# A change to a kernel

A Trainium2 kernel in Tile for eight cores. Each change is traced through the code before it is run; then its result is given, and at the end why.

## The inputs

From the reference program:

~~~python
D_MODEL = 2048
BATCH = 1
SEQ = 512
DEPTH = 1
DN_H = 8
DN_DK = 128
DN_DV = 128
DN_CHUNK = 64
CONV_K = 5
SWA_HQ = 8
SWA_HKV = 2
SWA_HD = 128
WINDOW = 128
BLOCK = 128
ROPE_DIM = SWA_HD // 4
ROPE_THETA = 500000.0
D_FF = 4 * D_MODEL
EPS = 1e-6
DN_QK = DN_H * DN_DK
DN_V = DN_H * DN_DV
DN_CONV_CH = 2 * DN_QK + DN_V
IN_SIZES = (DN_CONV_CH, DN_V, 2 * DN_H, 2 * DN_H, SWA_HQ * SWA_HD, 2 * SWA_HKV * SWA_HD, 2 * D_MODEL)
IN_WIDTH = DN_CONV_CH + DN_V + 4 * DN_H + SWA_HQ * SWA_HD + 2 * SWA_HKV * SWA_HD + 2 * D_MODEL
kernel_name = "hybrid_deltanet_swa_adaln_block"
_drawn_inputs = setup_float32
def setup_float32(seed: int = 0) -> dict:
    key = jax.random.key(0)
    ks = jax.random.split(key, 20)
    f32 = jnp.float32
    def dense(k, shape, fan_in):
        return jax.random.normal(k, shape, f32) * (fan_in ** -0.5)
    def gain(k, n):
        return 1.0 + 0.02 * jax.random.normal(k, (DEPTH, n), f32)
    x = jax.random.normal(ks[0], (BATCH, SEQ, D_MODEL), f32)
    c = jax.random.normal(ks[1], (BATCH, D_MODEL), f32)
    w_ada = dense(ks[2], (DEPTH, D_MODEL, 6 * D_MODEL), D_MODEL)
    b_ada = 0.02 * jax.random.normal(ks[3], (DEPTH, 6 * D_MODEL), f32)
    norm1_w = gain(ks[4], D_MODEL)
    w_in = dense(ks[5], (DEPTH, D_MODEL, IN_WIDTH), D_MODEL)
    conv_w = dense(ks[6], (DEPTH, CONV_K, DN_CONV_CH), CONV_K)
    dn_a_log = jnp.log(jax.random.uniform(ks[7], (DEPTH, 2, DN_H), f32, minval=1.0, maxval=16.0))
    dt = jnp.exp(jax.random.uniform(ks[8], (DEPTH, 2, DN_H), f32,
                                    minval=math.log(1e-3), maxval=math.log(1e-1)))
    dn_dt_bias = dt + jnp.log(-jnp.expm1(-dt))
    dn_out_norm_w = gain(ks[9], DN_DV)
    w_dn_proj = dense(ks[10], (DEPTH, DN_V, D_MODEL), DN_V)
    q_norm_w = gain(ks[11], SWA_HD)
    k_norm_w = gain(ks[12], SWA_HD)
    sink = jax.random.normal(ks[13], (DEPTH, SWA_HQ), f32)
    w_swa_proj = dense(ks[14], (DEPTH, SWA_HQ * SWA_HD, D_MODEL), SWA_HQ * SWA_HD)
    w_out = dense(ks[15], (DEPTH, D_MODEL, D_MODEL), D_MODEL)
    norm2_w = gain(ks[16], D_MODEL)
    w_mlp_in = dense(ks[17], (DEPTH, D_MODEL, D_FF), D_MODEL)
    w_mlp_out = dense(ks[18], (DEPTH, D_FF, D_MODEL), D_FF)
    return {"x": x, "c": c, "w_ada": w_ada, "b_ada": b_ada, "norm1_w": norm1_w, "w_in": w_in,
            "conv_w": conv_w, "dn_a_log": dn_a_log, "dn_dt_bias": dn_dt_bias,
            "dn_out_norm_w": dn_out_norm_w, "w_dn_proj": w_dn_proj, "q_norm_w": q_norm_w,
            "k_norm_w": k_norm_w, "sink": sink, "w_swa_proj": w_swa_proj, "w_out": w_out,
            "norm2_w": norm2_w, "w_mlp_in": w_mlp_in, "w_mlp_out": w_mlp_out}
def setup_float32(seed=0):
    import zlib
    import numpy as np
    out = dict(_drawn_inputs(seed))
    spreads = {}
    factors = {'norm1_w': 7.587,
     'dn_out_norm_w': 8.0,
     'q_norm_w': 8.0,
     'k_norm_w': 8.0,
     'sink': 8.0,
     'norm2_w': 15.571}
    for name, (base, spread) in spreads.items():
        noise = np.random.default_rng([zlib.crc32(name.encode()), seed]).standard_normal(out[name].shape)
        drawn = base * np.exp(spread * noise) if base else spread * noise
        out[name] = __import__('jax').numpy.asarray(drawn.astype(out[name].dtype))
    for name, factor in factors.items():
        out[name] = (out[name] * factor).astype(out[name].dtype)
    return out
def setup_inputs():
    return {k: jnp.asarray(v).astype(jnp.bfloat16) for k, v in setup_float32(0).items()}
~~~

## The kernel

This version passes the check below. Parts that the changes do not touch are left out, as marked.

~~~python
import numpy as np
import ml_dtypes
from concourse import bass, mybir
AF = mybir.ActivationFunctionType
ALU = mybir.AluOpType
AX = mybir.AxisListType
BF = mybir.dt.bfloat16
F32 = mybir.dt.float32
EPS = 1e-6
NC8 = ("core_a", "core_b", "hbm")
GROUPS = [list(range(8))]
DBG = None
SB = 206 * 1024
def input_shard_spec():
    return {
        "x": (None, NC8, None),
        "w_dn_proj": (None, None, NC8),
        "w_swa_proj": (None, None, NC8),
        "w_out": (None, None, NC8),
        "w_mlp_in": (None, None, NC8),
        "w_mlp_out": (None, None, NC8),
        "norm2_w": (None, NC8),
# ... lines 23 to 58 left out
    def pack(dd, dt):
        off, o, arrs = {}, 0, []
        for k, v in dd.items():
            off[k] = (o, v.shape[1])
            o += v.shape[1]
            arrs.append(v.astype(dt))
        return np.ascontiguousarray(np.concatenate(arrs, axis=1)), off
    return pack(cb, ml_dtypes.bfloat16), pack(cf, np.float32)
def kernel(tc, ins, outs):
    nc = tc.nc
    pid = nc.partition_id()
    V, S, G, T = nc.vector, nc.scalar, nc.gpsimd, nc.tensor
# ... lines 71 to 74 left out
    def dbg(name, ap):
        if DBG is not None:
            DBG(nc, name, ap)
    placed = []
    slots = {}
    uid = [0]
    def tl(shape, dt, name, s, e, bufs=1):
        n = int(np.prod(shape[1:])) * mybir.dt.size(dt)
        n = (n + 31) // 32 * 32
        uid[0] += 1
        if bufs > 1 and name in slots:
            offs, i = slots[name]
            slots[name][1] += 1
            return P.tile(shape, dt, name=f"{name}_{uid[0]}", offset=offs[i % bufs])
        offs = []
        for _ in range(bufs):
            busy = sorted((o, o + m) for o, m, s0, e0 in placed if not (e0 < s or e < s0))
            o = 0
            for lo, hi in busy:
                if o + n <= lo:
                    break
                o = max(o, hi)
            assert o + n <= SB, f"no room for {name}: {o + n}"
            placed.append((o, n, s, e))
            offs.append(o)
        if bufs > 1:
            slots[name] = [offs, 1]
        return P.tile(shape, dt, name=f"{name}_{uid[0]}", offset=offs[0])
    last = []
    def ld(out, in_, after=None, depth=2):
        i = nc.sync.dma_start(out=out, in_=in_)
        dep = after if after is not None else (last[-depth] if len(last) >= depth else None)
        if dep is not None:
            tc.add_manual_dep(i.ins, dep.ins.name,
                              mybir.DependencyInfo(mybir.DependencyClass.Sync, mybir.DependencyReason.DATA),
                              reason="load pacing")
        last.append(i)
        return i
    per = tc.sbuf_pool(name="per", bufs=1)
    psp = tc.psum_pool(name="psp", bufs=1)
    with per as P, psp as PP:
        NB = {"A": 2, "B": 2, "C": 2, "D": 1, "E": 1}
        cnt = [0]
        def ps(tag, shape, dt=F32):
            cnt[0] += 1
            return PP.tile(shape, dt, name=f"ps{cnt[0]}_{tag}", tag=tag, bufs=NB[tag])
        acts, loads = {}, {}
        SETS = {0: "silu_and_others", 1: "natural_log_exp_and_others", 2: "silu_and_others",
                3: "natural_log_exp_and_others", 4: "silu_and_others", 5: "natural_log_exp_and_others",
                6: "silu_and_others", 7: "natural_log_exp_and_others"}
        def act(ph, out, in_, f, **kw):
            if ph not in loads:
                loads[ph] = S.preload_act_table_set(SETS[ph])
                acts[ph] = []
            acts[ph].append(S.activation(out, in_, f, **kw))
        def order(a, b):
            tc.add_manual_dep(a.ins, b.ins.name,
                              mybir.DependencyInfo(mybir.DependencyClass.NoSync, mybir.DependencyReason.DATA),
                              reason="activation table phase")
        def after(a, b):
            tc.add_manual_dep(a.ins, b.ins.name,
                              mybir.DependencyInfo(mybir.DependencyClass.Sync, mybir.DependencyReason.DATA),
                              reason="load pacing")
        class Sends:
            def __init__(self, outs_, stream):
                self.cm = tc.collective(replica_groups=GROUPS, shared_outs=outs_, sems=len(outs_), stream=stream)
                self.cc = self.cm.__enter__()
                self.n = 0
            def ag(self, dst, src, pat="R p f -> S p R f"):
                sem = self.cc.sems[self.n]
                self.n += 1
                inc = self.cc.remote_dma_broadcast_einops(dst, src, remote_sem=sem,
                                                          **{"rearrange" if "(S" in pat.split("->")[0] else "repeat": pat})
                self.cc.wait_inc(sem, inc, acquire=[dst])
            def close(self):
                self.cm.__exit__(None, None, None)
# ... lines 151 to 157 left out
        S.dma_start(out=cb[:, 0:256], in_=cb_d[:, 0:256])
        S.dma_start(out=stage[0:16, :], in_=ins["c"][0].rearrange("(k p) -> k p", p=128))
# ... lines 160 to 162 left out
        for m in range(2):
            S.dma_start(out=stb[18 + 6 * m:24 + 6 * m, :],
                              in_=ins["b_ada"][0].rearrange("(j c) -> j c", j=6)[:, bass.ds(pid * 256 + m * 128, 128)])
        def CB(n, r=slice(None)):
            o, w = cbo[n]
            return cb[r, o:o + w]
        def CF(n, r=slice(None)):
            o, w = cfo[n]
            return cf[r, o:o + w]
        ident, identf = CB("ident"), CF("ident")
        epst = tl([128, 1], F32, "epst", 0, 9)
        V.memset(epst[:], EPS)
        wdn = tl([128, 8, 256], BF, "wdn", 2, 3)
        wsp = tl([128, 8, 256], BF, "wsp", 2, 3)
        wout = tl([128, 16, 256], BF, "wout", 2, 4)
        w1p = [tl([128, 2, 1024], BF, f"w1p{i}", 2 if i < 5 else 3, 5) for i in range(8)]
        vecA = tl([128, 16], F32, "vecA", 0, 9)
        vecB = tl([128, 30], F32, "vecB", 0, 9)
        vecC = tl([128, 16], F32, "vecC", 0, 9)
        csilu = tl([128, 16], BF, "csilu", 0, 4)
        tg = {(i, h): tl([128, 2, 128], BF, f"tg{i}{h}", 2, 3) for i in range(4) for h in range(2)}
        xTs = tl([128, 2, 4, 128], BF, "xTs", 1.5, 4)
        g1h = tl([128, 2], F32, "g1h", 2, 4)
        s2 = tl([128, 2], F32, "s2", 2, 4)
        g2b = tl([128, 256], F32, "g2b", 2, 6)
        sW = tl([128, 8], F32, "sW", 3, 5)
        YSW = tl([128, 8, 512], BF, "YSW", 2, 3)
        YDN = [tl([128, 8, 256], BF, f"YDN{h}", 2.2, 3) for h in range(2)]
        HS = [slice(1, 3), slice(0, 4, 3)]
# ... lines 192 to 198 left out
        for d in range(2):
            for t in (Xi[d], Vi[d]):
                G.tensor_copy(out=t[:], in_=ident.unsqueeze(1).to_broadcast([128, 4, 128]))
        xp = {}
        for s in range(3):
            xp[s] = tl([128, 516], BF, f"xp{s}", 0, 1.8)
            G.memset(xp[s][:, 0:2], 0.0)
            G.memset(xp[s][:, 514:516], 0.0)
        wa = {}
        def load_ada(j, **kw):
            wa[j] = tl([128, 16, 256], BF, "wa", 0, 4, bufs=2)
            src = w_ada[:, bass.ds(pid * 256 + j * 2048, 256)].rearrange("(k p) c -> p k c", p=128)
            for i in range(2):
                ld(wa[j][:, i * 8:(i + 1) * 8, :], src[:, i * 8:(i + 1) * 8, :], **kw)
        WBA = tl([128, 8, 2, 32], BF, "WBA", 0, 1)
        load_ada(0, depth=9)
        nc.sync.dma_start(out=stb[0:16, :], in_=ins["norm1_w"][0].rearrange("(k p) -> k p", p=128))
        nc.sync.dma_start(out=stb[16:18, :], in_=ins["norm2_w"][0].rearrange("(k p) -> k p", p=128))
        load_ada(1, depth=9)
        nc.sync.dma_start(out=wbas[:], in_=w_in[bass.ds(pid * 256, 256), 4096:4128].rearrange("(m p) c -> p m c", p=128))
        def load_win(tile, off, w, c0=0, **kw):
            return ld(tile[:, :, c0:c0 + w], w_in[:, bass.ds(off, w)].rearrange("(k p) c -> p k c", p=128), **kw)
        wk = tl([128, 16, 128], BF, "wk", 0, 1)
        wq = tl([128, 16, 128], BF, "wq", 0, 1.7)
        wv = tl([128, 16, 128], BF, "wv", 0, 1.7)
        wsw = tl([128, 16, 384], BF, "wsw", 0, 2.5)
        wz = tl([128, 16, 128], BF, "wz", 0, 2.5)
        wg = tl([128, 16, 512], BF, "wg", 0, 3)
        wkv_ = w_in[:, bass.ds(pid * 128 + 1024, 128)].rearrange("(k p) c -> p k c", p=128)
        ld(wk[:, 0:8, :], wkv_[:, 0:8, :], depth=9)
        for s in range(3):
            nc.sync.dma_start(out=stc[5 * s:5 + 5 * s, :],
# ... lines 231 to 239 left out
        pv = ps("D", [128, 16], BF)
        T.transpose(pv[:], stage[0:16, :], ident[0:16, 0:16])
        V.tensor_copy(out=vecA[:], in_=pv[:])
        pv = ps("E", [128, 30], BF)
        pvb = T.transpose(pv[:], stb[0:30, :], ident[0:30, 0:30])
        V.tensor_copy(out=vecB[:], in_=pv[:])
        def rsq(ph, out, in_, n, p=-0.5):
            act(ph, out, in_, AF.Ln, scale=1.0 / n, bias=epst[0:out.shape[0], :])
            act(ph, out, out, AF.Exp, scale=p)
        mhalf = tl([128, 1], F32, "mhalf", 0, 9)
        V.memset(mhalf[:], -0.5)
        def rsp(out, in_, n, f=1.0):
            V.tensor_scalar(out, in_, f / n, f * EPS, ALU.mult, ALU.add)
            G.tensor_tensor(out, out, mhalf[:].to_broadcast(list(out.shape)), ALU.pow)
        bmod = vecB[:, 18:30].rearrange("p (m j) -> p j m", m=2)
        gmm = [None]
        def gemv_steps(js, gp):
            for a, j in enumerate(js):
                for m in range(2):
                    for k in range(16):
                        gmm[0] = T.matmul(gp[:, a, m:m + 1], lhsT=wa[j][:, k, m * 128:(m + 1) * 128],
                                          rhs=csilu[:, k:k + 1], start=(k == 0), stop=(k == 15))
                        yield
        def gemv(js, tag):
            gp = ps(tag, [128, len(js), 2])
            for _ in gemv_steps(js, gp):
                pass
            return gp
# ... lines 268 to 272 left out
            pt = ps("C", [128, 8, 64], BF)
# ... lines 274 to 302 left out
        warm = ps("C", [128, 512])
        for i in range(5):
            wm = T.matmul(warm[:], lhsT=ident, rhs=wa[1][:, 14:16, :].rearrange("p a b -> p (a b)"),
                           start=True, stop=True)
            order(wm, pvb)
            order(wm, gml)
        s1 = tl([128, 8, 2], F32, "s1", 0, 1)
        V.scalar_tensor_tensor(s1[:], M1[:, :, 2:4], 1.0, vecB[:, 0:16].rearrange("p (r m) -> p r m", m=2),
                               ALU.add, ALU.mult)
        mods = []
        hT = tl([128, 16, 512], BF, "hT", 0, 3)
        def modulate(k0, k1):
            for k in range(k0, k1):
                dst, src = hT[:, k, :].rearrange("p (r t) -> p r t", r=8), hTp[k // 4][:, :, k % 4, :]
                sc_, sh_ = s1[:, k // 2, k % 2:k % 2 + 1], M1[:, k // 2, k % 2:k % 2 + 1]
                if k % 4 == 3:
                    S.activation(dst, src, AF.Identity, scale=sc_, bias=sh_)
                    continue
                i = V.tensor_scalar(dst, src, sc_, sh_, ALU.mult, ALU.add)
                if k >= 8:
                    order(i, dgl)
                mods.append(i)
        modulate(0, 8)
        gate = mods[0]
        pv = ps("E", [128, 16], BF)
        T.transpose(pv[:], stc[0:16, :], ident[0:16, 0:16])
        order(V.tensor_copy(out=vecC[:], in_=pv[:]), mods[5])
        dg = {}
        for s in (1, 0, 2):
            for j in range(5):
                dg[s, j] = tl([128, 128], BF, f"dg{s}{j}", 0, 1.8)
                i = (V if s == 1 else G).tensor_scalar(dg[s, j][:], ident, vecC[:, 5 * s + j:5 * s + j + 1], None, ALU.mult)
                if s == 1:
                    dgl = i
        modulate(8, 16)
        ld(cb[:, 256:768], cb_d[:, 256:768], after=gate)
        load_win(wq, pid * 128, 128, after=gate)
        ld(cf[:], cf_d[:], after=gate)
        ld(cb[:, 768:], cb_d[:, 768:], after=gate)
        kvh = (pid // 4) * 128
        nc.sync.dma_start(out=sinkb[:], in_=ins["sink"][:].broadcast_to([128, 1]))
        nc.sync.dma_start(out=qkw[:, 0, :], in_=ins["q_norm_w"][:].broadcast_to([128, 128]))
        nc.sync.dma_start(out=qkw[:, 1, :], in_=ins["k_norm_w"][:].broadcast_to([128, 128]))
        load_win(wsw, kvh + 5152, 128, 128)
        load_win(wsw, kvh + 5408, 128, 256)
        load_win(wv, pid * 128 + 2048, 128)
        load_win(wsw, pid * 128 + 4128, 128, 0)
        load_win(wz, pid * 128 + 3072, 128)
        load_win(wg, pid * 256 + 5664, 256, 0)
        load_win(wg, pid * 256 + 5664 + 2048, 256, 256)
        load_ada(2)
        load_ada(3)
        pmm = []
        def proj(wt, c0=0, steps=(), n=0):
            pp = ps("A", [128, 512])
            for k in range(16):
                rhs = hT[:, k, :]
                pmm[:] = [T.matmul(pp[:], lhsT=wt[:, k, c0:c0 + 128], rhs=rhs, start=(k == 0), stop=(k == 15))] + pmm
                for _ in zip(range(n), steps):
                    order(gmm[0], pmm[0])
            return pp
        def sm(name, dt=F32):
            return tl([128, 2, 4], dt, name, 1, 2.5)
        def sg_tmp():
            return tl([128, 4, 128], F32, "sgt", 1, 3, bufs=2)
        kpp = ps("A", [128, 512])
        pba = ps("D", [128, 4, 32])
        for k in range(16):
            kmm = T.matmul(kpp[:], lhsT=wk[:, k, :], rhs=hT[:, k, :], start=(k == 0), stop=(k == 15))
            for k_ in range(12, 16) if k == 15 else (k,) if k < 12 else ():
                for blk in range(4):
                    bam = T.matmul(pba[:, blk, :], lhsT=hT[:, k_, blk * 128:(blk + 1) * 128], rhs=WBA[:, k_ // 2, k_ % 2, :],
# ... lines 375 to 380 left out
        def dn_proj(s, wt):
            pp = kpp if wt is wk else proj(wt)
            if s == 1:
                V.tensor_copy(out=xp[s][:, 256:514], in_=pp[:, 254:512])
                xpc[0] = S.copy(out=xp[s][:, 2:256], in_=pp[:, 0:254])
            else:
                xpc[0] = S.copy(out=xp[s][:, 2:514], in_=pp[:])
        def dn_conv(s):
            pc = ps("A", [128, 4, 128])
            for blk in range(4):
                for j in range(5):
                    T.matmul(pc[:, blk, :], lhsT=xp[s][:, blk * 128 + j:blk * 128 + j + 128], rhs=dg[s, j][:],
                             start=(j == 0), stop=(j == 4))
            o = tl([128, 4, 128], BF, f"tok{s}", 1, 2.5)
            act(2 if s == 1 else 4, o[:], pc[:], AF.Silu)
            tok[s] = o
        spt = [tl([128, 4, 4], F32, f"spt{i}", 1, 2.5) for i in range(3)]
# ... lines 398 to 412 left out
        V.tensor_copy(out=gp2[:, 0], in_=g[:])
# ... lines 414 to 423 left out
        V.tensor_copy(out=Gc[:], in_=pg[:, 0])
# ... lines 425 to 430 left out
        RB, EA, EQ = [], [], []
        for d in range(2):
            rb = ps("B", [128, 4, 128])
# ... lines 434 to 440 left out
        def l2(s):
            for n in range(4):
                sqt = tl([128, 128], F32, "sqt", 1, 2, bufs=2)
                if s == 1:
                    l2i[0] = V.scalar_tensor_tensor(sqt[:], tok[s][:, n, :], 1.0, tok[s][:, n, :], ALU.mult, ALU.mult,
                                                    accum_out=ssn[:, s, n:n + 1])
                else:
                    S.activation(sqt[:], tok[s][:, n, :], AF.Square, accum_out=ssn[:, s, n:n + 1])
            if s == 1:
                rsq(3, ssn[:, s, :], ssn[:, s, :], 1.0)
            else:
                rsp(ssn[:, s, :], ssn[:, s, :], 1.0, 128.0)
        sci = [None]
        def scaled(name, src, col, eng, st=1.5, prev=None):
            o = tl([128, 4, 128], BF, name, st, 2.5)
            if eng is G:
                G.tensor_tensor(o[:], src[:], col.unsqueeze(2).to_broadcast([128, 4, 128]), ALU.mult)
            else:
                for n in range(4):
                    sci[0] = eng.tensor_scalar(o[:, n, :], src[:, n, :], col[:, n:n + 1], None, ALU.mult)
                    if prev is not None:
                        order(sci[0], prev)
            return o
        trl = [None]
        def transp(name, src, eng=None, st=1.5):
            o = tl([128, 4, 128], BF, name, st, 2.5)
            pt = ps("C", [128, 4, 128], BF)
            for n in range(4):
                trl[0] = T.transpose(pt[:, n, :], src[:, n, :], ident)
            (eng or S.copy)(out=o[:], in_=pt[:])
            return o
# ... lines 472 to 505 left out
        kkp = ps("C", [128, 4, 128])
# ... lines 507 to 509 left out
        A = []
# ... lines 511 to 523 left out
        def kv_block():
            KV = tl([128, 8, 256], BF, "KV", 1.5, 2.5)
# ... lines 526 to 555 left out
            pp = ps("A", [128, 256])
# ... lines 557 to 569 left out
        def halves(ap, l, h):
            return ap.rearrange("p n (k h b) -> p n k h b", h=2, b=1 << l)[:, :, :, h, :]
# ... lines 572 to 578 left out
                zp = ps("B", [128, 4, 64])
# ... lines 580 to 592 left out
                qp = ps("C", [128, 2, 4, 64])
# ... lines 594 to 607 left out
        def gates(h, steps=(), blocks=(2, 3, 0, 1), prev=None):
            for i in blocks:
                pp = ps("A", [128, 2, 128])
                for k in range(16):
                    gt_ = T.matmul(pp[:], lhsT=wg[:, k, i * 128:(i + 1) * 128],
                             rhs=hT[:, k, :].rearrange("p (b t) -> p b t", b=4)[:, HS[h], :],
                             start=(k == 0), stop=(k == 15))
                    if prev is not None:
                        order(gt_, prev)
                    for _ in zip(range(1), steps):
                        order(gmm[0], gt_)
                if h:
                    act(6, tg[i, h][:], pp[:], AF.Tanh, scale=0.5)
                    continue
                graw[i, h] = tl([128, 2, 128], F32, f"graw{i}{h}", 2.2, 2.8)
                grc.append(S.copy(out=graw[i, h][:], in_=pp[:]))
            for i in blocks if h == 0 else ():
                act(6, tg[i, h][:], graw[i, h][:], AF.Tanh, scale=0.5)
            return gt_
# ... lines 627 to 632 left out
        kqp = ps("B", [128, 4, 128])
# ... lines 634 to 641 left out
        pp = ps("A", [128, 4, 128])
# ... lines 643 to 647 left out
        S.copy(out=qraw[:], in_=pp[:])
# ... lines 649 to 653 left out
        V.tensor_copy(out=qT[:], in_=pt[:])
        nwT = []
        for d in range(2):
            wp = ps("B", [128, 4, 128])
# ... lines 658 to 660 left out
            S.mul(w[:], wp[:], -1.0)
            nwT.append(w)
        oT = [ps("C", [128, 2, 128]) for _ in range(2)]
        seen = set()
        St, Sb = [None, None], [None, None]
        left = {0: 3, 1: 4, 2: 4, 3: 3}
        def omm(n, lhsT, rhs):
            h, i = pos[n]
            left[n] -= 1
            T.matmul(oT[h][:, i, :], lhsT=lhsT, rhs=rhs, start=(h not in seen), stop=(left[n] == 0),
                     skip_group_check=True)
            seen.add(h)
        onw = tl([128, 1], F32, "onw", 2, 2.5)
        V.tensor_scalar(onw[:], vecC[:, 15:16], 1.0, None, ALU.mult)
        ydn = [tl([128, 2, 128], BF, f"ydn{h}", 2, 3) for h in range(2)]
        ylast = [None]
        for i in range(4):
            for d in range(2):
                n = i if d == 0 else 3 - i
                vp = ps("B", [128, 128])
                T.matmul(vp[:], lhsT=Vi[d][:, n, :], rhs=vb[d][:, n, :], start=True, stop=(i == 0))
                if i:
                    T.matmul(vp[:], lhsT=nwT[d][:, n, :], rhs=Sb[d][:], start=False, stop=True)
                vn = tl([128, 128], BF, f"vn{d}", 2.2, 2.5, bufs=2)
                S.copy(out=vn[:], in_=vp[:])
                if i < 3:
                    sp = ps("B", [128, 128])
# ... lines 688 to 691 left out
                if i < 3:
                    nb_ = tl([128, 128], BF, f"Sb{d}", 2.2, 2.5, bufs=2)
                    nf_ = tl([128, 128], F32, f"Sf{d}", 2.2, 2.5, bufs=2)
                    if i:
                        V.scalar_tensor_tensor(nb_[:], St[d][:], eGl[:, d, n:n + 1], sp[:], ALU.mult, ALU.add)
                        V.scalar_tensor_tensor(nf_[:], St[d][:], eGl[:, d, n:n + 1], sp[:], ALU.mult, ALU.add)
                    else:
                        V.tensor_copy(out=nb_[:], in_=sp[:])
                        V.tensor_copy(out=nf_[:], in_=sp[:])
                    St[d], Sb[d] = nf_, nb_
        zraw = tl([128, 512], F32, "zraw", 2, 2.2)
        zs = tl([128, 4, 128], F32, "zs", 2, 2.5)
        zf = zs[:].rearrange("p a b -> p (a b)")
        gpb = ps("E", [128, 2, 2])
        pz = proj(wz, 0, gemv_steps([2, 3], gpb), 4)
        S.copy(out=zraw[:], in_=pz[:])
        S.activation(zf, zraw[:], AF.Abs)
        act(5, zf, zf, AF.Exp, scale=-1.0)
        act(5, zf, zf, AF.Ln, bias=1.0)
        zm = tl([128, 512], F32, "zm", 2, 2.2)
        G.tensor_scalar(zm[:], zraw[:], 0.0, None, ALU.min)
        G.tensor_tensor(zf, zm[:], zf, ALU.subtract)
        act(5, zf, zf, AF.Exp)
        G.tensor_tensor(zf, zf, zraw[:], ALU.mult)
        modB = tl([128, 2, 2], F32, "modB", 2, 2.5)
        V.tensor_tensor(modB[:], gpb[:], bmod[:, 2:4, :], ALU.add)
        V.tensor_scalar(g1h[:], modB[:, 0, :], 0.5, None, ALU.mult)
        km.ag(M2[:], modB[:, 1, :])
        km.close()
        ya = Sends([YDN[0][:], YDN[1][:], YSW[:]], None)
        def dn_out(h):
            so = tl([128, 2, 128], BF, "so", 2.2, 2.5, bufs=2)
            S.activation(so[:], oT[h][:], AF.Square)
            pss = ps("B", [128, 256])
            T.matmul(pss[:], lhsT=CB("ones"), rhs=so[:].rearrange("p a b -> p (a b)"), start=True, stop=True)
            oz = tl([128, 2, 128], F32, "oz", 2.2, 2.5, bufs=2)
            V.scalar_tensor_tensor(oz[:], oT[h][:], onw[:], zs[:, HS[h], :], ALU.mult, ALU.mult)
            rso = tl([128, 2, 128], F32, "rso", 2.2, 2.5, bufs=2)
            rsq(5, rso[:].rearrange("p a b -> p (a b)"), pss[:], 128)
            ylast[0] = V.tensor_tensor(ydn[h][:], oz[:], rso[:], ALU.mult)
            ya.ag(YDN[h][:], ydn[h][:].rearrange("p a b -> p (a b)"))
        dn_out(0)
        dn_out(1)
# ... lines 735 to 737 left out
        order(V.tensor_copy(out=sinkf[:, 0:1], in_=sinkb[:]), l2k)
# ... lines 739 to 742 left out
        slot = {n: pos[n][0] * 2 + pos[n][1] for n in range(4)}
        prT = tl([128, 4, 3, 128], BF, "prT", 2.2, 2.5)
        prs = {}
        for tag, grp in (("E", (1,)), ("D", (2,)), ("E", (0, 3))):
            w = 384 if len(grp) == 1 else 256
            a, b = slot[grp[0]], slot[grp[-1]] + 1
            sc = ps(tag, [128, len(grp), w])
            for c, n in enumerate(grp):
                k0 = max(0, n - 1)
                for j in range(w // 128):
                    sj = sc[:, c, j * 128:(j + 1) * 128]
                    bj = (k0 + j - n + 1) * 128
                    if k0 + j != n:
                        order(T.matmul(sj, lhsT=ident, rhs=CB("band")[:, bj:bj + 128], start=True, stop=False), swmm)
                    T.matmul(sj, lhsT=qT[:, n, :], rhs=KVg[:, k0 + j, 0:128], start=(k0 + j == n), stop=True)
            V.tensor_reduce(st[:, 0, a:b], sc[:], AX.X, ALU.max)
            V.tensor_scalar(st[:, 1, a:b], st[:, 0, a:b], -scl, sinkf[:, 1:2], ALU.mult, ALU.min)
            pr = tl([128, len(grp), w], BF, f"pr{a}", 2.2, 2.5)
            for c, n in enumerate(grp):
                act(5, pr[:, c, :], sc[:, c, :], AF.Exp, scale=scl, bias=st[:, 1, a + c:a + c + 1],
                    accum_out=st[:, 2, a + c:a + c + 1])
                sxs.append(acts[5][-1])
            act(5, st[:, 3, a:b], st[:, 1, a:b], AF.Exp, bias=sinkf[:, 0:1])
            V.tensor_tensor(st[:, 4, a:b], st[:, 2, a:b], st[:, 3, a:b], ALU.add)
            V.reciprocal(st[:, 5, a:b], st[:, 4, a:b])
            for c, n in enumerate(grp):
                V.tensor_scalar(pr[:, c, :], pr[:, c, :], st[:, 5, a + c:a + c + 1], None, ALU.mult)
                prs[n] = pr[:, c, :]
        for tag, grp, w in (("D", (1, 2), 3), ("E", (0, 3), 2)):
            ptp = ps(tag, [128, 2, w, 128], BF)
            for c, n in enumerate(grp):
                for j in range(w):
                    T.transpose(ptp[:, c, j, :], prs[n][:, j * 128:(j + 1) * 128], ident)
            a = slot[grp[0]]
            V.tensor_copy(out=prT[:, a:a + 2, 0:w, :], in_=ptp[:])
        po = ps("D", [128, 4, 128])
        for n in (1, 2, 0, 3):
            k0, nk = max(0, n - 1), 3 if n in (1, 2) else 2
            for j in range(nk):
                T.matmul(po[:, slot[n], :], lhsT=KVg[:, k0 + j, 128:256], rhs=prT[:, slot[n], j, :],
                         start=(j == 0), stop=(j == nk - 1))
        yswc = S.copy(out=ysw[:].rearrange("p h i c -> p (h i) c"), in_=po[:])
        order(yswc, ylast[0])
        ya.ag(YSW[:], ysw[:].rearrange("p h a b -> p (h a b)"))
        ya.close()
        gates(0)
        order(sxs[1], grc[0])
        order(sxs[2], grc[1])
        ld(wsp[:], ins["w_swa_proj"][0].rearrange("(k p) c -> p k c", p=128))
        ld(wdn[:], ins["w_dn_proj"][0].rearrange("(k p) c -> p k c", p=128))
        load_ada(4)
        load_ada(5)
        w1v = ins["w_mlp_in"][0].rearrange("(k p) c -> p k c", p=128)
        for i in range(4):
            ld(w1p[i][:], w1v[:, i * 2:(i + 1) * 2, :], after=(ylast[0], ylast[0], yswc, yswc)[i])
        wov = ins["w_out"][0].rearrange("(k p) c -> p k c", p=128)
        def gt(name, a, b):
            return tl([128, 8, 512], BF, name, a, b)
        MG = [[tl([128, 8, 256], BF, f"MG{h}{m}", 3, 4) for m in range(2)] for h in range(2)]
        XW = [[tl([128, 8, (288, 256)[h]], BF, f"XW{h}{m}", 3, 5) for m in range(2)] for h in range(2)]
        for m in range(2):
            V.tensor_copy(out=XW[0][m][:, :, 256:257], in_=M2[:, :, m:m + 1])
        SSQ = [tl([8, 2, 256], BF, f"SSQ{h}", 3, 5) for h in range(2)]
        mx = Sends([MG[h][m][:] for h in range(2) for m in range(2)] +
                   [ap for h in range(2) for ap in (XW[h][0][:, :, 0:256], XW[h][1][:, :, 0:256], SSQ[h][:].rearrange("r i t -> r (i t)"))], "w")
        swp, mg, ppd, mgl = {}, {}, {}, [None]
        def branch(h, w, Y, tag):
            pp = ps(tag, [128, 2, 2, 128])
            for m in range(2):
                for r_ in range(8):
                    bmm[0] = T.matmul(pp[:, m].rearrange("p a b -> p (a b)"), lhsT=w[:, r_, m * 128:(m + 1) * 128],
                                      rhs=Y(r_), start=(r_ == 0), stop=(r_ == 7))
                    if bmm[1] is not None:
                        order(bmm[0], bmm[1])
            return pp
        def swa_side(h):
            pp = branch(h, wsp, lambda r_: YSW[:, r_, h * 256:(h + 1) * 256], "C")
            swp[h] = tl([128, 2, 2, 128], F32, f"swp{h}", 3, 3.2)
            for m in range(2):
                V.scalar_tensor_tensor(swp[h][:, m], tg[2 + m, h][:], 1.0, pp[:, m], ALU.add, ALU.mult)
            mg[h] = tl([128, 2, 2, 128], BF, f"mg{h}", 3, 3.2)
        def merge(h, m):
            tm = tl([128, 2, 128], F32, "tm", 3, 3.2, bufs=2)
            V.scalar_tensor_tensor(tm[:], tg[m, h][:], 1.0, ppd[h][:, m], ALU.add, ALU.mult)
            mgl[0] = V.tensor_tensor(mg[h][:, m], tm[:], swp[h][:, m], ALU.add)
            mx.ag(MG[h][m][:], mg[h][:, m].rearrange("p a b -> p (a b)"))
        bmm = [None, None]
        cs32 = tl([128, 16], F32, "cs32", 3, 3.2)
        V.tensor_copy(out=cs32[:], in_=csilu[:])
        gacc = tl([128, 2, 256], F32, "gacc", 3, 3.2)
        def gemv_v(k0, k1):
            for k in range(k0, k1):
                for a, j in enumerate((4, 5)):
                    if k == 0:
                        order(V.tensor_scalar(gacc[:, a, :], wa[j][:, k, :], cs32[:, k:k + 1], None, ALU.mult), kvi)
                    else:
                        V.scalar_tensor_tensor(gacc[:, a, :], wa[j][:, k, :], cs32[:, k:k + 1], gacc[:, a, :],
                                               ALU.mult, ALU.add)
        ppd[0] = branch(0, wdn, lambda r_: YDN[0][:, r_, :], "B")
        gemv_v(0, 6)
        bmm[1] = gates(1, (), (2, 3), bmm[0])
        swa_side(0)
        for i in range(2):
            ld(wout[:, i * 8:(i + 1) * 8, :], wov[:, i * 8:(i + 1) * 8, :], after=bmm[0])
        merge(0, 0)
        merge(0, 1)
        gemv_v(6, 16)
        ghl = tl([128, 2, 2, 256], BF, "ghl", 3, 3.2)
        V.tensor_copy(out=ghl[:, 0], in_=gacc[:])
        V.tensor_tensor(ghl[:, 1], gacc[:], ghl[:, 0], ALU.subtract)
        bmm[1] = gates(1, (), (0,), bmm[0])
        ppd[1] = branch(1, wdn, lambda r_: YDN[1][:, r_, :], "B")
        swa_side(1)
        merge(1, 0)
        glast = gates(1, (), (1,), bmm[0])
        merge(1, 1)
        gpc = ps("D", [128, 2, 2])
        for a in range(2):
            for m in range(2):
                for i in range(2):
                    order(T.matmul(gpc[:, a, m:m + 1], lhsT=ghl[:, i, a, m * 128:(m + 1) * 128], rhs=CB("ones")[:, 0:1],
                                   start=(i == 0), stop=(i == 1)), glast)
        modC = tl([128, 2, 2], F32, "modC", 3, 4)
        order(V.tensor_tensor(modC[:], gpc[:], bmod[:, 4:6, :], ALU.add), mgl[0])
        V.scalar_tensor_tensor(s2[:], modC[:, 0, :], 1.0, vecB[:, 16:18], ALU.add, ALU.mult)
        g2p = tl([128, 2, 2], BF, "g2p", 3, 4)
        V.tensor_copy(out=g2p[:, 0], in_=modC[:, 1, :])
        V.tensor_tensor(g2p[:, 1], modC[:, 1, :], g2p[:, 0], ALU.subtract)
        for i in range(4, 8):
            ld(w1p[i][:], w1v[:, i * 2:(i + 1) * 2, :])
        w2 = tl([128, 64, 256], BF, "w2", 3.2, 6)
        w2v = ins["w_mlp_out"][0].rearrange("(q p) c -> p q c", p=128)
        x1 = [tl([128, 2, 2, 128], F32, f"x1{h}", 4, 6) for h in range(2)]
        sig = []
        sqs = []
        def ssum(h, prev):
            pssq = ps("D", [1, 256])
            for m in range(2):
                order(T.matmul(pssq[:], lhsT=CB("ones")[:, 0:1], rhs=sqs[h][:, m].rearrange("p a b -> p (a b)"),
                               start=(m == 0), stop=(m == 1)), prev)
            ssr = tl([1, 2, 256], BF, f"ssr{h}", 4, 5)
            V.tensor_copy(out=ssr[:, 0], in_=pssq[:])
            V.tensor_tensor(ssr[:, 1], pssq[:], ssr[:, 0], ALU.subtract)
            mx.ag(SSQ[h][:].rearrange("r i t -> r (i t)"), ssr[:].rearrange("p i t -> p (i t)"), "R p f -> S (R p) f")
        for h in range(2):
            if h == 1:
                pgb = ps("C", [128, 256])
                for m in range(2):
                    for i in range(2):
                        order(T.matmul(pgb[:, m * 128:(m + 1) * 128], lhsT=g2p[:, i, m:m + 1].to_broadcast([128, 128]),
                                       rhs=ident, start=(i == 0), stop=(i == 1)), omm_)
                V.tensor_copy(out=g2b[:], in_=pgb[:])
            xw = tl([128, 2, 2, 128], BF, f"xw{h}", 4, 4)
            sq = tl([128, 2, 2, 128], BF, "sq", 4, 5, bufs=2)
            for m in range(2):
                po = ps("AB"[m], [128, 2, 128])
                for k in range(16):
                    mk, r_ = k // 8, k % 8
                    pre = omm_ if m and not k and not h else None
                    omm_ = T.matmul(po[:].rearrange("p a b -> p (a b)"), lhsT=wout[:, 2 * r_ + mk, m * 128:(m + 1) * 128],
                                    rhs=MG[h][mk][:, r_, :], start=(k == 0), stop=(k == 15))
                    if pre is not None:
                        order(omm_, pre)
                    if h and not m and k == 12:
                        ssum(0, omm_)
                V.scalar_tensor_tensor(x1[h][:, m], po[:], g1h[:, m:m + 1], xTs[:, m, HS[h], :], ALU.mult, ALU.add)
                S.activation(xw[:, m], x1[h][:, m], AF.Copy, scale=s2[:, m:m + 1])
                mx.ag(XW[h][m][:, :, 0:256], xw[:, m].rearrange("p a b -> p (a b)"))
            S.activation(sq[:], x1[h][:], AF.Square)
            sqs.append(sq)
        rs2 = tl([128, 2, 2], F32, "rs2", 4, 6)
        def sigma(h, after):
            sg = tl([128, 256], F32, f"sig{h}", 4, 5)
            psg = ps("D", [128, 256])
            for i in range(2):
                order(T.matmul(psg[:], lhsT=CB("ones", slice(0, 8)), rhs=SSQ[h][:, i, :], start=(i == 0), stop=(i == 1)), after)
            rsq(7, sg[:], psg[:], 2048, 0.5)
            sig.append(sg)
            pr2 = ps("E", [128, 2])
            for t in range(2):
                for i in range(2):
                    order(T.matmul(pr2[:, t:t + 1], lhsT=SSQ[h][:, i, t * 128:(t + 1) * 128],
                                   rhs=CB("ones", slice(0, 8))[:, 0:1], start=(i == 0), stop=(i == 1)), after)
            V.tensor_scalar(rs2[:, h, :], pr2[:], 1.0 / 2048, EPS, ALU.mult, ALU.add)
            V.reciprocal(rs2[:, h, :], rs2[:, h, :])
        U = {(h, q): gt(f"U{h}{q}", 5, 6) for h in range(2) for q in range(4)}
        mmq = {}
        us = None
        for h in range(2):
            for q in range(4):
                zt = tl([128, 2, 256], F32, "zt", 5, 5, bufs=2)
                for jj in range(2):
                    j = 2 * q + jj
                    w = (257, 256)[h]
                    acc = ps("AB"[jj], [128, w])
                    for k in range(16):
                        mk, r_ = k // 8, k % 8
                        mm = T.matmul(acc[:], lhsT=w1p[r_][:, mk, j * 128:(j + 1) * 128],
                                      rhs=XW[h][mk][:, r_, 0:w], start=(k == 0), stop=(k == 15))
                    if h == 0:
                        V.tensor_copy(out=sW[:, j:j + 1], in_=acc[:, 256:257])
                    if j == 0:
                        sigma(h, mm)
                        if h == 0:
                            ssum(1, mm)
                            mx.close()
                            for i in range(16):
                                ld(w2[:, i * 4:(i + 1) * 4, :], w2v[:, i * 4:(i + 1) * 4, :], **({"after": mm} if i < 2 else {}))
                    V.scalar_tensor_tensor(zt[:, jj, :], sig[h][:], sW[:, j:j + 1], acc[:, 0:256], ALU.mult, ALU.add)
                if h == 0:
                    mmq[q] = mm
                S.activation(zt[:], zt[:], AF.Relu)
                u = tl([128, 2, 256], BF, "u", 5, 6, bufs=3)
                S.activation(u[:], zt[:], AF.Square)
                if us is None:
                    us = Sends([U[h_, q_][:] for h_ in range(2) for q_ in range(4)], None)
                us.ag(U[h, q][:], u[:].rearrange("p a b -> p (a b)"))
        us.close()
        x1t = tl([128, 2, 2, 256], F32, "x1t", 5, 6)
        for h in range(2):
            px = ps("C", [128, 2, 2, 128])
            for m in range(2):
                for i in range(2):
                    order(T.transpose(px[:, i, m, :], x1[h][:, m, i, :], identf), mmq[h])
            V.tensor_copy(out=x1t[:, h].rearrange("p i (m c) -> p i m c", m=2), in_=px[:])
        tiles = [(0, 0, 0, 256), (0, 1, 0, 256), (1, 0, 0, 256), (1, 1, 0, 192), (1, 1, 192, 64)]
        of = [tl([128, 8, 256], BF, f"of{i}", 6, 6) for i in range(4)]
        fin = Sends([of[2 * h + i][:, :, c0:c0 + cw] for h, i, c0, cw in tiles], "w")
        st_ = []
        for e, (h, i, c0, cw) in enumerate(tiles):
            t = (1, 2, 0, 3)[2 * h + i]
            acc = ps("A", [128, cw])
            for q in range(4):
                for jj in range(2):
                    for r_ in range(8):
                        T.matmul(acc[:], lhsT=U[h, q][:, r_, jj * 256 + i * 128:jj * 256 + (i + 1) * 128],
                                 rhs=w2[:, r_ * 8 + 2 * q + jj, c0:c0 + cw],
                                 start=(q == 0 and jj == 0 and r_ == 0), stop=(q == 3 and jj == 1 and r_ == 7))
            o1 = tl([128, cw], F32, f"o1{cw}", 6, 6, bufs=2)
            o1i = V.scalar_tensor_tensor(o1[:], acc[:], rs2[:, h, i:i + 1], g2b[:, c0:c0 + cw], ALU.mult, ALU.mult)
            o2 = tl([128, cw], BF, f"o2{cw}", 6, 6, bufs=3)
            V.tensor_tensor(o2[:], o1[:], x1t[:, h, i, c0:c0 + cw], ALU.add)
            fin.ag(of[2 * h + i][:, :, c0:c0 + cw], o2[:])
            if c0 + cw == 256:
                st_.append((t, 2 * h + i))
            while st_ and e not in (2, 3):
                t_, f_ = st_.pop(0)
                si = nc.sync.dma_start(out=outs[0][0, t_ * 128:(t_ + 1) * 128, :], in_=of[f_][:].rearrange("p r c -> p (r c)"))
                if f_ == 2:
                    after(si, o1i)
        fin.close()
        for p_ in range(1, 8):
# ... lines 995 to 1000 left out
~~~

## The check

Each version is built for the chip and then run in the instruction-level simulator with its race detector on. The run must end, and the outputs must be finite and agree with the reference within bounds. A version can fail by a data race, a semaphore race, a deadlock, NaN or inf, wrong values, a read of memory that it has not written, or a refusal by the build. The simulator fills memory that was never written with NaN and refuses most reads of bytes that still belong to an earlier tile. Tile gives a tile its slot at its first write; tiles of one tag take their slots in the order in which the code first writes them, while other ready work may be reordered; a deadlock over slots is found when the kernel is built. The race detector takes semaphore waits and drains, with what follows from them, as order. Queue order serves between TensorE's matmuls and transposes, except in the row-tile case below; on another engine it does not order a compute instruction's write after an earlier compute instruction's read, whatever the distance. It also counts as data races, when nothing orders them, two engines on one PSUM bank and 32-partition quadrant, reads included; two matmuls from different row tiles of one tiling mode into one bank and quadrant; and two Pool instructions in which different Q7 cores both read or both write the same 16 partitions, the cores being counted from each operand's start partition. A wait on an engine's compute instruction covers its earlier compute instructions. Most reads of SBUF or PSUM bytes last written under another tensor's name are refused, padding included.

## Change 1, to the kernel above

~~~diff
--- before.py
+++ after.py
@@ -206,7 +206,7 @@
             G.memset(xp[s][:, 514:516], 0.0)
         wa = {}
         def load_ada(j, **kw):
-            wa[j] = tl([128, 16, 256], BF, "wa", 0, 4, bufs=2)
+            wa[j] = tl([128, 16, 256], BF, "wa", 0, 4, bufs=2) if j < 5 else tl([128, 16, 256], BF, "wa5", 4, 6)
             src = w_ada[:, bass.ds(pid * 256 + j * 2048, 256)].rearrange("(k p) c -> p k c", p=128)
             for i in range(2):
                 ld(wa[j][:, i * 8:(i + 1) * 8, :], src[:, i * 8:(i + 1) * 8, :], **kw)
@@ -350,8 +350,8 @@
         load_win(wz, pid * 128 + 3072, 128)
         load_win(wg, pid * 256 + 5664, 256, 0)
         load_win(wg, pid * 256 + 5664 + 2048, 256, 256)
-        load_ada(2)
         load_ada(3)
+        load_ada(4)
         pmm = []
         def proj(wt, c0=0, steps=(), n=0):
             pp = ps("A", [128, 512])
@@ -702,8 +702,8 @@
         zraw = tl([128, 512], F32, "zraw", 2, 2.2)
         zs = tl([128, 4, 128], F32, "zs", 2, 2.5)
         zf = zs[:].rearrange("p a b -> p (a b)")
-        gpb = ps("E", [128, 2, 2])
-        pz = proj(wz, 0, gemv_steps([2, 3], gpb), 4)
+        gpb = ps("E", [128, 1, 2])
+        pz = proj(wz, 0, gemv_steps([3], gpb), 2)
         S.copy(out=zraw[:], in_=pz[:])
         S.activation(zf, zraw[:], AF.Abs)
         act(5, zf, zf, AF.Exp, scale=-1.0)
@@ -713,10 +713,9 @@
         G.tensor_tensor(zf, zm[:], zf, ALU.subtract)
         act(5, zf, zf, AF.Exp)
         G.tensor_tensor(zf, zf, zraw[:], ALU.mult)
-        modB = tl([128, 2, 2], F32, "modB", 2, 2.5)
-        V.tensor_tensor(modB[:], gpb[:], bmod[:, 2:4, :], ALU.add)
-        V.tensor_scalar(g1h[:], modB[:, 0, :], 0.5, None, ALU.mult)
-        km.ag(M2[:], modB[:, 1, :])
+        modB = tl([128, 2], F32, "modB", 2, 2.5)
+        V.tensor_tensor(modB[:], gpb[:, 0], bmod[:, 3, :], ALU.add)
+        km.ag(M2[:], modB[:])
         km.close()
         ya = Sends([YDN[0][:], YDN[1][:], YSW[:]], None)
         def dn_out(h):
@@ -790,12 +789,14 @@
         order(sxs[2], grc[1])
         ld(wsp[:], ins["w_swa_proj"][0].rearrange("(k p) c -> p k c", p=128))
         ld(wdn[:], ins["w_dn_proj"][0].rearrange("(k p) c -> p k c", p=128))
-        load_ada(4)
-        load_ada(5)
+        load_ada(2)
         w1v = ins["w_mlp_in"][0].rearrange("(k p) c -> p k c", p=128)
         for i in range(4):
             ld(w1p[i][:], w1v[:, i * 2:(i + 1) * 2, :], after=(ylast[0], ylast[0], yswc, yswc)[i])
         wov = ins["w_out"][0].rearrange("(k p) c -> p k c", p=128)
+        for i in range(2):
+            ld(wout[:, i * 8:(i + 1) * 8, :], wov[:, i * 8:(i + 1) * 8, :])
+        ld(w1p[4][:], w1v[:, 8:10, :])
         def gt(name, a, b):
             return tl([128, 8, 512], BF, name, a, b)
         MG = [[tl([128, 8, 256], BF, f"MG{h}{m}", 3, 4) for m in range(2)] for h in range(2)]
@@ -827,12 +828,12 @@
             mgl[0] = V.tensor_tensor(mg[h][:, m], tm[:], swp[h][:, m], ALU.add)
             mx.ag(MG[h][m][:], mg[h][:, m].rearrange("p a b -> p (a b)"))
         bmm = [None, None]
-        cs32 = tl([128, 16], F32, "cs32", 3, 3.2)
+        cs32 = tl([128, 16], F32, "cs32", 3, 6)
         V.tensor_copy(out=cs32[:], in_=csilu[:])
         gacc = tl([128, 2, 256], F32, "gacc", 3, 3.2)
         def gemv_v(k0, k1):
             for k in range(k0, k1):
-                for a, j in enumerate((4, 5)):
+                for a, j in enumerate((4, 2)):
                     if k == 0:
                         order(V.tensor_scalar(gacc[:, a, :], wa[j][:, k, :], cs32[:, k:k + 1], None, ALU.mult), kvi)
                     else:
@@ -842,8 +843,6 @@
         gemv_v(0, 6)
         bmm[1] = gates(1, (), (2, 3), bmm[0])
         swa_side(0)
-        for i in range(2):
-            ld(wout[:, i * 8:(i + 1) * 8, :], wov[:, i * 8:(i + 1) * 8, :], after=bmm[0])
         merge(0, 0)
         merge(0, 1)
         gemv_v(6, 16)
@@ -863,18 +862,17 @@
                     order(T.matmul(gpc[:, a, m:m + 1], lhsT=ghl[:, i, a, m * 128:(m + 1) * 128], rhs=CB("ones")[:, 0:1],
                                    start=(i == 0), stop=(i == 1)), glast)
         modC = tl([128, 2, 2], F32, "modC", 3, 4)
-        order(V.tensor_tensor(modC[:], gpc[:], bmod[:, 4:6, :], ALU.add), mgl[0])
+        for a, j in enumerate((4, 2)):
+            order(V.tensor_tensor(modC[:, a, :], gpc[:, a, :], bmod[:, j, :], ALU.add), mgl[0])
+        V.tensor_scalar(g1h[:], modC[:, 1, :], 0.5, None, ALU.mult)
         V.scalar_tensor_tensor(s2[:], modC[:, 0, :], 1.0, vecB[:, 16:18], ALU.add, ALU.mult)
-        g2p = tl([128, 2, 2], BF, "g2p", 3, 4)
-        V.tensor_copy(out=g2p[:, 0], in_=modC[:, 1, :])
-        V.tensor_tensor(g2p[:, 1], modC[:, 1, :], g2p[:, 0], ALU.subtract)
-        for i in range(4, 8):
+        for i in range(5, 8):
             ld(w1p[i][:], w1v[:, i * 2:(i + 1) * 2, :])
         w2 = tl([128, 64, 256], BF, "w2", 3.2, 6)
         w2v = ins["w_mlp_out"][0].rearrange("(q p) c -> p q c", p=128)
         x1 = [tl([128, 2, 2, 128], F32, f"x1{h}", 4, 6) for h in range(2)]
         sig = []
-        sqs = []
+        sqs, xwi = [], []
         def ssum(h, prev):
             pssq = ps("D", [1, 256])
             for m in range(2):
@@ -885,13 +883,6 @@
             V.tensor_tensor(ssr[:, 1], pssq[:], ssr[:, 0], ALU.subtract)
             mx.ag(SSQ[h][:].rearrange("r i t -> r (i t)"), ssr[:].rearrange("p i t -> p (i t)"), "R p f -> S (R p) f")
         for h in range(2):
-            if h == 1:
-                pgb = ps("C", [128, 256])
-                for m in range(2):
-                    for i in range(2):
-                        order(T.matmul(pgb[:, m * 128:(m + 1) * 128], lhsT=g2p[:, i, m:m + 1].to_broadcast([128, 128]),
-                                       rhs=ident, start=(i == 0), stop=(i == 1)), omm_)
-                V.tensor_copy(out=g2b[:], in_=pgb[:])
             xw = tl([128, 2, 2, 128], BF, f"xw{h}", 4, 4)
             sq = tl([128, 2, 2, 128], BF, "sq", 4, 5, bufs=2)
             for m in range(2):
@@ -905,11 +896,21 @@
                         order(omm_, pre)
                     if h and not m and k == 12:
                         ssum(0, omm_)
-                V.scalar_tensor_tensor(x1[h][:, m], po[:], g1h[:, m:m + 1], xTs[:, m, HS[h], :], ALU.mult, ALU.add)
-                S.activation(xw[:, m], x1[h][:, m], AF.Copy, scale=s2[:, m:m + 1])
+                x1i = V.scalar_tensor_tensor(x1[h][:, m], po[:], g1h[:, m:m + 1], xTs[:, m, HS[h], :], ALU.mult, ALU.add)
+                xwi.append(S.activation(xw[:, m], x1[h][:, m], AF.Copy, scale=s2[:, m:m + 1]))
                 mx.ag(XW[h][m][:, :, 0:256], xw[:, m].rearrange("p a b -> p (a b)"))
             S.activation(sq[:], x1[h][:], AF.Square)
             sqs.append(sq)
+        load_ada(5, after=xwi[1])
+        gac5 = tl([128, 256], F32, "gac5", 4, 6)
+        for k in range(16):
+            if k == 0:
+                g5 = [V.tensor_scalar(gac5[:], wa[5][:, k, :], cs32[:, k:k + 1], None, ALU.mult)]
+            else:
+                g5.append(V.scalar_tensor_tensor(gac5[:], wa[5][:, k, :], cs32[:, k:k + 1], gac5[:], ALU.mult, ALU.add))
+        gh5 = tl([128, 2, 256], BF, "gh5", 4, 6)
+        V.tensor_copy(out=gh5[:, 0], in_=gac5[:])
+        V.tensor_tensor(gh5[:, 1], gac5[:], gh5[:, 0], ALU.subtract)
         rs2 = tl([128, 2, 2], F32, "rs2", 4, 6)
         def sigma(h, after):
             sg = tl([128, 256], F32, f"sig{h}", 4, 5)
@@ -948,9 +949,10 @@
                             mx.close()
                             for i in range(16):
                                 ld(w2[:, i * 4:(i + 1) * 4, :], w2v[:, i * 4:(i + 1) * 4, :], **({"after": mm} if i < 2 else {}))
-                    V.scalar_tensor_tensor(zt[:, jj, :], sig[h][:], sW[:, j:j + 1], acc[:, 0:256], ALU.mult, ALU.add)
-                if h == 0:
-                    mmq[q] = mm
+                    zti = V.scalar_tensor_tensor(zt[:, jj, :], sig[h][:], sW[:, j:j + 1], acc[:, 0:256], ALU.mult, ALU.add)
+                    if h:
+                        order(g5[2 * j], zti)
+                mmq[h, q] = mm
                 S.activation(zt[:], zt[:], AF.Relu)
                 u = tl([128, 2, 256], BF, "u", 5, 6, bufs=3)
                 S.activation(u[:], zt[:], AF.Square)
@@ -958,13 +960,32 @@
                     us = Sends([U[h_, q_][:] for h_ in range(2) for q_ in range(4)], None)
                 us.ag(U[h, q][:], u[:].rearrange("p a b -> p (a b)"))
         us.close()
-        x1t = tl([128, 2, 2, 256], F32, "x1t", 5, 6)
+        x1t = tl([128, 2, 2, 256], BF, "x1t", 5, 6)
         for h in range(2):
-            px = ps("C", [128, 2, 2, 128])
+            xb = tl([128, 2, 2, 128], BF, "xb", 5, 6, bufs=2)
+            S.copy(out=xb[:], in_=x1[h][:])
+            px = ps("C", [128, 2, 2, 128], BF)
             for m in range(2):
                 for i in range(2):
-                    order(T.transpose(px[:, i, m, :], x1[h][:, m, i, :], identf), mmq[h])
+                    order(T.transpose(px[:, i, m, :], xb[:, m, i, :], ident), mmq[1, 3])
             V.tensor_copy(out=x1t[:, h].rearrange("p i (m c) -> p i m c", m=2), in_=px[:])
+        g5m, pgm5 = [], []
+        gp5 = ps("C", [128, 2])
+        for m in range(2):
+            for i in range(2):
+                g5m.append(T.matmul(gp5[:, m:m + 1], lhsT=gh5[:, i, m * 128:(m + 1) * 128], rhs=CB("ones")[:, 0:1],
+                               start=(i == 0), stop=(i == 1)))
+        mod5 = tl([128, 2], F32, "mod5", 5, 6)
+        V.tensor_tensor(mod5[:], gp5[:], bmod[:, 5, :], ALU.add)
+        g2p = tl([128, 2, 2], BF, "g2p", 5, 6)
+        V.tensor_copy(out=g2p[:, 0], in_=mod5[:])
+        V.tensor_tensor(g2p[:, 1], mod5[:], g2p[:, 0], ALU.subtract)
+        pgb = ps("C", [128, 256])
+        for m in range(2):
+            for i in range(2):
+                pgm5.append(T.matmul(pgb[:, m * 128:(m + 1) * 128], lhsT=g2p[:, i, m:m + 1].to_broadcast([128, 128]),
+                               rhs=ident, start=(i == 0), stop=(i == 1)))
+        V.tensor_copy(out=g2b[:], in_=pgb[:])
         tiles = [(0, 0, 0, 256), (0, 1, 0, 256), (1, 0, 0, 256), (1, 1, 0, 192), (1, 1, 192, 64)]
         of = [tl([128, 8, 256], BF, f"of{i}", 6, 6) for i in range(4)]
         fin = Sends([of[2 * h + i][:, :, c0:c0 + cw] for h, i, c0, cw in tiles], "w")
@@ -975,9 +996,11 @@
             for q in range(4):
                 for jj in range(2):
                     for r_ in range(8):
-                        T.matmul(acc[:], lhsT=U[h, q][:, r_, jj * 256 + i * 128:jj * 256 + (i + 1) * 128],
+                        om_ = T.matmul(acc[:], lhsT=U[h, q][:, r_, jj * 256 + i * 128:jj * 256 + (i + 1) * 128],
                                  rhs=w2[:, r_ * 8 + 2 * q + jj, c0:c0 + cw],
                                  start=(q == 0 and jj == 0 and r_ == 0), stop=(q == 3 and jj == 1 and r_ == 7))
+                        for x_ in (g5m if (e, q, jj, r_) == (0, 1, 1, 0) else pgm5 if (e, q, jj, r_) == (0, 2, 1, 0) else ()):
+                            order(x_, om_)
             o1 = tl([128, cw], F32, f"o1{cw}", 6, 6, bufs=2)
             o1i = V.scalar_tensor_tensor(o1[:], acc[:], rs2[:, h, i:i + 1], g2b[:, c0:c0 + cw], ALU.mult, ALU.mult)
             o2 = tl([128, cw], BF, f"o2{cw}", 6, 6, bufs=3)
~~~

### Trace

1. The hunks, in order.
 - `load_ada`: j < 5 keeps the two `wa` slots; j = 5 gets its own 8 KiB tile `wa5`, phases 4 to 6.
 - Early loads become 3, 4 instead of 2, 3.
 - `gpb` shrinks to [128,1,2] (tag E); the gemv runs for [3], 2 steps per trip.
 - `modB` becomes [128,2] and feeds `M2`; `g1h` moves away.
 - Late loads: `load_ada(2)`; `wout` and `w1p[4]` move up.
 - `cs32` lives to 6; `gemv_v` takes (4, 2); the old `wout` load goes.
 - `modC` is written in two parts, `g1h` comes from it, `g2p` goes; the w1p loop starts at 5.
 - `xwi` is added and the early `pgb` removed.
 - `load_ada(5)`, `gac5`, `gh5` are added; `zti` orders `g5`; `mmq` is rekeyed.
 - `x1t` and its transposes become BF through `xb`; `gp5`, `mod5`, `g2p`, `pgb` follow (tag C).
 - Output matmuls order `g5m` and `pgm5`.

2. `wa` slots. The calls come as 0, 1, 3, 4, 2. The first call returns `offs[0]` and stores index 1, so the slots are 0, 1, 0, 1, 0. Does j = 2 overwrite bytes still needed? Slot 0 then holds `wa[3]`, whose only reader is the gemv inside `proj(wz, ...)`, emitted before `load_ada(2)`. The tile's release makes the DMA wait. `wa[4]` in slot 1 stays until `gemv_v(6, 16)`, and nothing else claims slot 1. Closed by that order.

3. Gemv count. Steps for [3]: 1 x 2 x 16 = 32 matmuls. `proj` makes 16 trips, and `zip(range(n), steps)` with n = 2 takes exactly two each, since the range ends before another step is pulled. Trip 0 issues k = 0, 1 of m = 0; trip 8 starts m = 1; trip 15 issues k = 14, 15 with stop. So `gpb[:, 0]` is complete before `modB` reads it. The two columns share one bank of E: the second start clears bits, not data, and the first group has ended by then.

4. Which vector is which. Before: modB rows were j = 2 (`g1h`) and 3 (`M2`); modC rows were 4 (`s2`) and 5 (`g2b`). Now `bmod[:, 3, :]` goes to `modB`; the loop over (4, 2) adds bmod 4 to row 0 and bmod 2 to row 1, matching `gemv_v`'s a = 0, 1. `s2` reads row 0 and `g1h` row 1 times 0.5; `mod5` adds bmod 5. Indices agree. `g1h` is written before the first `x1` in program order, so Tile gives the dependence. `modB[:]` has the [128,2] shape the old slice had.

5. Moved loads. `wout` is now paced on `last[-2]`: `w1p[2]` and `w1p[3]`, which wait on `yswc`. Could the early load hit live bytes or close a cycle? Its tile starts at phase 2, so it can overlie only tiles ending below 2 (`wk`, `wq`, `wv`, `dg`, ...), whose readers precede `yswc` in the code and do not read `wout`. `w1p[4]` is declared with start 2 (`i < 5`), loaded once, and the later loop starts at 5. Every index 0 to 7 is loaded exactly once. No cycle appears.

6. `wa5`. `tl` calls a tile busy unless `e0 < s or e < s0`, so `wa5` (4 to 6) avoids `MG`, `wout` and `xw*`, all ending at 4, and `w2` and `U`, which reach into its interval. `cs32` was extended to 6 to match; `csilu` ends at 4 but is copied earlier. The DMA waits on `xwi[1]` (h = 0, m = 1), an ACT instruction emitted earlier that needs no phase-5 load. The `w2` loads follow in `last`: 0 and 1 after `mm`, later ones paced. Nothing in that chain returns to `xwi`.

7. The `g5` chain. `order(g5[2 * j], zti)` makes g5[0] follow zti(h=1, j=0), g5[6] follow j = 3, g5[14] follow j = 7. These edges point from earlier code to later code; the edge `order(sxs[1], grc[0])` has that direction too, and the question is whether a cycle arises. `zti` at h = 1 needs `sig[1]`, `sW`, `acc` and the `zt` slot; none reads `gac5`, `wa5` or `gh5`. The readers of `gh5` are the subtract that forms `gh5[:, 1]` and `g5m`. Are any overlaid tiles waiting on g5? `gac5`, `gh5`, `wa5`, `cs32` all live to 6, so neither `U` nor `of` (start 6) overlies them. Acyclic. `gac5` in place on VectorE is a same-engine read after write, which the Trainium skill's VectorE page says needs a semaphore; Tile generates those for tracked tiles.

8. PSUM tag C in the tail. Order of first writes: px(h=0), px(h=1), gp5, pgb over two slots. px needs `mmq[1, 3]`, the last phase-5 matmul, and `xb`. gp5 waits for the first px's copy, pgb for the second's, both independent of `of` or `acc`. `g5m` follows om_ at e = 0, q = 1, jj = 1, r = 0; `pgm5` follows q = 2. Those matmuls use tag A and need `U` and `w2` only. `o1i` at e = 0 needs `g2b`, hence `pgb`, and comes after the group ends. The interleaved groups sit in other banks, so the zero-region rule of the Trainium skill's PSUM page is not met badly. In `gp5`, m = 1's start clears bits only after m = 0's pair has finished. No cycle.

9. New operands. px is [128,2,2,128] BF, 1024 bytes, in one bank; each transpose writes 128 contiguous 2-byte elements from an even offset, whole words. Input `xb` and `ident` are both BF. `S.copy` reads SBUF. `g2p` and `mod5` are written on VectorE before their readers. `mm` still exists for `mmq[h, q]`, and `omm_` still exists after `pgb` leaves the h loop.

10. Values. `x1t` is now rounded to bf16 before the sum, which is itself stored in bf16. That adds at most about half a bf16 unit of the residual, comparable with the output's own rounding. `x1` itself stays F32 for `xw` and `sq`. `g2b` keeps its two-part bf16 split.

11. Space. Growth: `wa5` 8192 bytes, `gac5` 1024, `gh5` 1024, `xb` 2 x 1024; `x1t` saves 2048. In phase 5, `U` 65,536, `w2` 32,768, `w1p` 32,768, `XW` 17,408, `wa5` 8,192 make 156,672 bytes, with zt, u, x1, sq, sig and small tiles adding about 17 KiB, against 210,944. The widths of `cb` and `cf` lie in left-out lines, and first-fit holes cannot be counted; a sizeable margin remains.

12. Weighing. No fault was followed to a failure. The riskiest new access is the late `wa[5]` read by `g5` with edges into later code, closed because no `zti` depends on `gac5` and `wa5` lives to 6. The remaining doubts are first-fit fragmentation and the bf16 residual. The forecast is a pass.

Verdict before the run: it passes the check (chance of passing: 81 in 100).

### Result

The version passed the check.

## Why change 1 passed

A near version deadlocked:

~~~text
concourse.bass_interp.DeadlockException: Deadlock detected!
Tile u_272_2136 (needed by I-2137, InstActivation from kernel.py::958) is waiting for a slot of tag 'offset=12704 bytes=1024 bufs=1 align_bytes=32' of pool 'per' (bufs=1); all of that tag's slots are held by u_266_2002.
Tile U10_259_1920 (needed by I-2004, InstRemoteDMABroadcastHostgenTriggerAnt from kernel.py::141) is waiting for a slot of tag 'offset=89280 bytes=8192 bufs=1 align_bytes=32' of pool 'per' (bufs=1); all of that tag's slots are held by wa_251_1892.
[cut]
~~~

From that version to this one:

~~~diff
--- before.py
+++ after.py
@@ -207,5 +207,5 @@
         wa = {}
         def load_ada(j, **kw):
-            wa[j] = tl([128, 16, 256], BF, "wa", 0, 4, bufs=2)
+            wa[j] = tl([128, 16, 256], BF, "wa", 0, 4, bufs=2) if j < 5 else tl([128, 16, 256], BF, "wa5", 4, 6)
             src = w_ada[:, bass.ds(pid * 256 + j * 2048, 256)].rearrange("(k p) c -> p k c", p=128)
             for i in range(2):
@@ -829,5 +829,5 @@
             mx.ag(MG[h][m][:], mg[h][:, m].rearrange("p a b -> p (a b)"))
         bmm = [None, None]
-        cs32 = tl([128, 16], F32, "cs32", 3, 5)
+        cs32 = tl([128, 16], F32, "cs32", 3, 6)
         V.tensor_copy(out=cs32[:], in_=csilu[:])
         gacc = tl([128, 2, 256], F32, "gacc", 3, 3.2)
@@ -903,5 +903,5 @@
             sqs.append(sq)
         load_ada(5, after=xwi[1])
-        gac5 = tl([128, 256], F32, "gac5", 4, 5)
+        gac5 = tl([128, 256], F32, "gac5", 4, 6)
         for k in range(16):
             if k == 0:
@@ -909,5 +909,5 @@
             else:
                 g5.append(V.scalar_tensor_tensor(gac5[:], wa[5][:, k, :], cs32[:, k:k + 1], gac5[:], ALU.mult, ALU.add))
-        gh5 = tl([128, 2, 256], BF, "gh5", 4, 5)
+        gh5 = tl([128, 2, 256], BF, "gh5", 4, 6)
         V.tensor_copy(out=gh5[:, 0], in_=gac5[:])
         V.tensor_tensor(gh5[:, 1], gac5[:], gh5[:, 0], ALU.subtract)
~~~

The risk is the late `wa[5]`. `load_ada(5, after=xwi[1])` fills it, and the sixteen `g5` steps read it deep into phase 5: `order(g5[2 * j], zti)` with j = 7 holds `g5[14]` behind the last h = 1 `zti`, and `g5[15]` follows through `gac5`.

In the near version this load took a `wa` slot declared `0, 4`. `tl` counts a placed tile as busy only where the phase intervals meet, so `U`, declared `5, 6`, could take the same bytes. The message shows it: U10 waits for the slot at offset 89280, 8192 bytes, held by `wa_251`. I-2004, from line 141, where `Sends` opens the collective `us`, needs U10, one of the eight outputs of that collective, and cannot start. The send of `u_266` comes behind that opening, so `u_266` stays held, and `u_272`, three `u` tiles later, waits for that slot.

The `j < 5 else ... "wa5", 4, 6` line meets both intervals, so first-fit keeps `U` off those bytes. The rule comes from `tl` in the code; the slot waits come from the message.

The two printed waits do not by themselves show a closed cycle; the code closes it. Counted by the `tl` calls, `u_266` and `u_272` are the h = 0 tiles of q = 0 and q = 3. The q = 3 `zt` stays held until `u_272` is written. With `bufs=2` the h = 1, q = 1 `zt` needs that slot, so the h = 1, j = 2 `zti` waits, `g5[4]` waits behind it, and `wa_251` is not released.

On a chip. No chip run of this version is shown, and a pass in the simulator leaves that open.

The trace in hindsight. The forecast was right. Steps 6 and 7 decided it: `wa5` overlaps `U` in phase, so they share no bytes, and no `zti` needs `g5`. One estimate is low: step 11's 17 KiB. The tiles `zt`, `u`, `x1`, `sq` and `sig` take 15,360 bytes, and `gac5`, `gh5`, `xb`, `x1t`, `g2b`, `SSQ` and `ssr` another 11,264, so about 26 KiB, which still leaves a margin. Recounted, the rest holds: the gemv is 32 matmuls at two per trip, the `wa` slots run 0, 1, 0, 1, 0, and 65,536 + 32,768 + 32,768 + 17,408 + 8,192 = 156,672 bytes. Step 11 rested on the widths of `cb` and `cf` in left-out lines and on an estimate of the small tiles. The result settles its space doubt and step 10's bf16 residual doubt, for this check only.

To carry over. When a load is moved later and its readers are ordered behind later work, check that the phases declared in its `tl` call reach its last reader, so that no tile needed before that reader can take its bytes.
